# A change to a kernel

A Trainium2 kernel in raw Bass. Each change is traced through the code before it is run; then its result is given, and at the end why.

## The inputs

From the reference program:

~~~python
D_MODEL = 1024
BATCH = 1
SEQ = 256
DEPTH = 2
GRID_W = 64
CTX_LEN = 256
EPS = 1e-6
A_HEADS = 4
A_HEAD_DIM = 128
A_WIDTH = A_HEADS * A_HEAD_DIM
SHORT_CONV_W = 5
DELTA_CHUNK = 64
B_Q_HEADS = 8
B_KV_HEADS = 2
B_HEAD_DIM = 64
B_GROUP = B_Q_HEADS // B_KV_HEADS
B_WIDTH = B_Q_HEADS * B_HEAD_DIM
B_KV_WIDTH = B_KV_HEADS * B_HEAD_DIM
ROPE_AXIS_PAIRS = B_HEAD_DIM // 4
ROPE_THETA = 10000.0
Q_BLOCK = 128
OFF_Z_A = 3 * A_WIDTH
OFF_BA_A = OFF_Z_A + A_WIDTH
OFF_Q_B = OFF_BA_A + 4 * A_HEADS
OFF_K_B = OFF_Q_B + B_WIDTH
OFF_V_B = OFF_K_B + B_KV_WIDTH
HYB_IN_WIDTH = OFF_V_B + B_KV_WIDTH
MIX_WIDTH = A_WIDTH + B_WIDTH
CONF_WIDTH = D_MODEL
CONF_KERNEL = 31
FFN_HIDDEN = ((8 * D_MODEL + 3 * 256 - 1) // (3 * 256)) * 256
N_EVEN = (DEPTH + 1) // 2
N_ODD = DEPTH // 2
F32 = jnp.float32
DEPTH_2 = 1
CHUNK = 64
S5_WIDTH = 512
S5_GROUP = 16
S5_GROUPS = S5_WIDTH // S5_GROUP
S5_STATE = 64
CONV_WIDTH = 512
CONV_K = 3
ATTN_HEADS = 8
HEAD_DIM = 64
N_BRANCH = 3
def setup_inputs(seed=0):
    out = dict(first_inputs(seed))
    for name, value in second_inputs(seed + 1).items():
        if name != "x":
            out[name + "_2"] = value
    return out
def setup_inputs(seed=0):
    import zlib
    import numpy as np
    out = dict(_drawn_inputs(seed))
    spreads = {}
    factors = {'hyb_out_norm': 9.218,
     'hyb_q_norm': 8.0,
     'hyb_k_norm': 8.0,
     'conf_b_in': 6.629,
     'conf_dw_b': 4.382,
     'conf_ln_b': 7.177,
     'conf_b_out': 4.943,
     'b_gate_2': 8.0,
     's5_a_re_2': 64.0,
     's5_a_im_2': 34.496,
     's5_log_dt_2': 37.712,
     's5_b_re_2': 46.912,
     's5_b_im_2': 48.6,
     's5_c_re_2': 48.84,
     's5_c_im_2': 48.08}
    for name, (base, spread) in spreads.items():
        noise = np.random.default_rng([zlib.crc32(name.encode()), seed]).standard_normal(out[name].shape)
        drawn = base * np.exp(spread * noise) if base else spread * noise
        out[name] = __import__('jax').numpy.asarray(drawn.astype(out[name].dtype))
    for name, factor in factors.items():
        out[name] = (out[name] * factor).astype(out[name].dtype)
    return out
~~~

## The kernel

This version passes the check below. Parts that the changes do not touch are left out, as marked.

~~~python
from contextlib import ExitStack
import numpy as np
import concourse.bass as bass
from concourse import mybir
F32 = mybir.dt.float32
BF16 = mybir.dt.bfloat16
ALU = mybir.AluOpType
ACT = mybir.ActivationFunctionType
AXX = mybir.AxisListType.X
P = 128
D = 1024
T = 256
KT = D // P
TT = T // P
# ... lines 15 to 20 left out
FFN_H = 2816
NF = FFN_H // P
NF2 = 4 * D // P
HYB_T = 1296
HYB_TC = HYB_T // 4
CTX_T = 272
V2C = 260
BIG = 1.0e30
LEVELS = 7
S5T = 16
HALF_PI = float(np.pi / 2)
PI = float(np.float32(np.pi))
# ... lines 33 to 52 stand in the diff
    ("conf_ln_g", 8), ("conf_ln_b", 8), ("hyb_conv", 12 * CONV_A), ("g_pre_mix_2", 8),
# ... lines 54 to 61 left out
def offsets(table):
    at, out = 0, {}
# ... lines 64 to 67 left out
COL_AT, NCOLS = offsets(COLS)
ROW_AT, NROWS = offsets(ROWS)
# ... lines 70 to 97 left out
        self.engine, self.sem, self.n = engine, sem, 0
    def mark(self, ins):
        self.n += 1
        ins.then_inc(self.sem, 1)
    def sync(self):
        self.engine.wait_ge(self.sem, self.n)
# ... lines 104 to 115 left out
USE = {}
def take_y(name):
    before = BANKS.n[4:7]
    USE[name] = BANKS.take(7), before
# ... lines 120 to 135 left out
for _l in range(1, LEVELS):
# ... lines 137 to 187 left out
USE["row", 5] = BANKS.turn(2, (2, 3))
# ... lines 189 to 217 stand in the diff
def build(nc, w, cols_in, rows_in, consts_in, b_out_in, c_bd_in, glu_in, b_in, x_in, ctx_in, out):
    ctx = ExitStack()
    with ctx:
        def sb(name, n, dt=F32):
            return ctx.enter_context(nc.sbuf_tensor(name, [P, n], dt))
        def sem(name):
            return ctx.enter_context(nc.semaphore(name))
        def view(t, at, *dims):
            n = int(np.prod(dims))
            v = t[:, at:at + n]
            if len(dims) == 2:
                return v.rearrange("p (a b) -> p a b", a=dims[0])
            if len(dims) == 3:
                return v.rearrange("p (a b c) -> p a b c", a=dims[0], b=dims[1])
            return v
        def bc_in(ap, n):
            return ap.unsqueeze(2).to_broadcast([ap.shape[0], ap.shape[1], n])
        def bc_out(ap, n):
            return ap.unsqueeze(1).to_broadcast([ap.shape[0], n, ap.shape[1]])
# ... lines 237 to 241 left out
        aT_t = sb("aT", KT * 2 * T)
        aT = view(aT_t, 0, KT, 2 * T)
# ... lines 244 to 248 left out
        arena = sb("arena", 16384)
        tok_t = sb("tok", TT * (HYB_T - 512) + TT * CTX_T)
        z_t = sb("z", TT * 512)
        o_t = sb("o", 1024)
        yT_t = sb("yT", KT * T)
# ... lines 254 to 256 left out
        cond = sb("cond", 16)
        mod_t = sb("mod", 2 * 96)
# ... lines 259 to 263 left out
        psum = ctx.enter_context(nc.psum_tensor("psum", [P, 8 * 512], F32))
        def bank(use):
            b = use[0] if isinstance(use, tuple) else use
            return psum[:, 512 * b:512 * b + 512]
        Y = psum[:, 2048:4096].rearrange("p (t n) -> p t n", t=TT)
        def slot(c):
            s = c % SLOTS
            return ring[:, s * SLOT:(s + 1) * SLOT]
        def col(name):
            at, n = COL_AT[name]
            return cols[:, at:at + n]
        def row(name):
            at, n = ROW_AT[name]
            return rows[:, at:at + n]
# ... lines 278 to 283 stand in the diff
        sin_t = const("sin").rearrange("p (t n) -> p t n", t=TT)
# ... lines 285 to 309 left out
        X = view(arena, 0, 8, 512)
        XT = view(arena, 4096, 8, 512)
# ... lines 312 to 340 left out
        cu = view(arena, 0, KT, T + CONF_K - 1)
        cc = view(arena, 2304, KT, T)
# ... lines 343 to 349 stand in the diff
        bank_free = [sem(f"bank_free{b}") for b in range(8)]
# ... lines 351 to 356 stand in the diff
        mod_ready = sem("mod_ready")
# ... lines 358 to 375 left out
        ln_sd, ln_x, conf_out = sem("ln_sd"), sem("ln_x"), sem("conf_out")
# ... lines 377 to 383 stand in the diff
        fa_mx, fa_exp, fa_norm, fa_half = sem("fa_mx"), sem("fa_exp"), sem("fa_norm"), sem("fa_half")
        gates_ready, merged = sem("gates_ready"), sem("merged")
        uT, q2T, k2T = (view(arena, 1024 * n, 4, T) for n in range(3))
        v2 = view(arena, 3072, TT, 2 * V2C)
# ... lines 388 to 392 left out
        bbd = view(arena, 7208, 2, 4, P)
# ... lines 394 to 400 left out
        etab = view(rowbc, 0, 2, 2, T)
        s5_m1, s5_m2 = diag[:, 0:512], diag[:, 512:1024]
        s5_wt, s5_zt = nrm_t[:, 0:512], nrm_t[:, 512:1024]
        s5_n1, s5_n2 = nrm_t[:, 1024:1536], nrm_t[:, 1536:2048]
        s_ri = view(z_t, 0, 2, 2, T)
# ... lines 406 to 426 left out
        def wait_full(eng, use):
            eng.wait_ge(bank_full[use[0]], use[1] + 1)
        def wait_read(eng, use):
            eng.wait_ge(bank_free[use[0]], use[1] + 1)
        def filled(ins, use):
            ins.then_inc(bank_full[use[0]], 1)
        def freed(ins, use):
# ... lines 434 to 467 stand in the diff
            sp.wait_ge(stored, 16 * TT)
        @block.tensor
        def _(pe):
            mm = nc.tensor.matmul
            def wait_ring(c, i=0):
                pe.wait_ge(ring_ready[c % SLOTS], 16 * (c // SLOTS + 1) + 16 * i)
# ... lines 474 to 478 left out
            def norm(i):
                pe.wait_ge(norm_x, 2 * (i + 1))
                src = ybuf if i == 0 else nrm
                for kp, use in enumerate(USE[f"norm{i}"]):
                    transposes(use, [src[:, t, k * P:(k + 1) * P]
                                     for k in (2 * kp, 2 * kp + 1) for t in range(TT)])
# ... lines 485 to 501 stand in the diff
                              weights[:, k * P:(k + 1) * P], rhs(k), start=(k == 0), stop=(k == KT - 1))
                return last
# ... lines 504 to 508 left out
            def wait_y(p):
# ... lines 510 to 512 left out
                for q, count in enumerate(before):
                    if count:
                        pe.wait_ge(bank_free[4 + q], count)
            def out_rows(c0, lhs, p, wait=None, bias=False):
# ... lines 517 to 522 left out
                for c in range(4):
                    wait_ring(c0 + c)
                    for kk in range(2):
# ... lines 526 to 528 left out
                        for t in range(TT):
                            for half in range(2):
                                at = kk * D + half * 512
# ... lines 532 to 538 left out
            def ffn(name, n, p, gated):
                c0, uses, at_out = FIRST[name], USE[name], (2 if gated else 1) * D
# ... lines 541 to 555 left out
                def block_out(c, use, parity, i=0, stop=False):
# ... lines 557 to 564 left out
                    else:
                        last.then_inc(ring_used, 1)
# ... lines 567 to 571 left out
                with pe.Fori(0, turns) as i:
                    for q in range(SLOTS):
                        j = 2 + q
                        block_in(c0 + j, uses[j], i)
                        block_out(c0 + j - 1, uses[j - 1], (j - 1) % 2, i)
                for j in range(2 + SLOTS * turns, n):
# ... lines 578 to 610 stand in the diff
            transposes(USE["att_qk"][2], [kctx[:, 0, :], kctx[:, 1, :], rot_a[:, 0, 512:640], rot_a[:, 1, 512:640]])
# ... lines 612 to 651 left out
            for n in range(6):
                wait_read(pe, USE["to_tok"][n])
                src = ktok[:, n, :] if n < 4 else qtok[:, n - 4, :]
# ... lines 655 to 911 left out
        def _(act):
# ... lines 913 to 921 left out
            def norm_stats(i):
                src = ybuf if i == 0 else h
                for t in range(TT):
                    if i == 0:
                        act.wait_ge(ctx_loaded, 16)
                    elif i == 1:
                        act.wait_ge(x_loaded, 16)
                    else:
                        act.wait_ge(h_ready, 2 * (i - 2) + t + 1)
                    fn(nrm[:, t, :], src[:, t, :], ACT.Square,
                       accum_out=nss[:, 2 * i + t:2 * i + t + 1]).then_inc(norm_ss, 1)
                act.wait_ge(norm_ms, i + 1)
                fn(nsd[:, 2 * i:2 * i + 2], nms[:, 2 * i:2 * i + 2], ACT.Sqrt).then_inc(norm_sd, 1)
            def norm_evac(i):
                at = T if i == 0 else 0
                for kp in (1, 3):
                    use = USE[f"norm{i}"][kp]
                    wait_full(act, use)
                    for j in range(2):
                        k = 2 * kp + j
                        last = fn(aT[:, k, at:at + T], bank(use)[:, j * T:(j + 1) * T], ACT.Identity,
                                  scale=ngain[:, i, k:k + 1], bias=nshift[:, i, k:k + 1])
                    freed(last, use)
            def row_copy(p):
                for half, use in enumerate(USE["row", p]):
                    wait_full(act, use)
                    freed(fn(rowbc[:, half * 512:half * 512 + 512], bank(use), ACT.Copy), use)
            def post_stats(p):
                use = USE["y", p][0]
                wait_full(act, use)
                for t in range(TT):
                    fn(ybuf[:, t, :], Y[:, t, :], ACT.Square,
                       accum_out=pss[:, 2 * p + t:2 * p + t + 1]).then_inc(post_ss, 1)
                act.wait_ge(post_ms, p + 1)
                fn(psd[:, 2 * p:2 * p + 2], pms[:, 2 * p:2 * p + 2], ACT.Sqrt).then_inc(post_sd, 1)
            def ffn(name, n, func, stage):
                uses = USE[name]
                def one(j, i=0):
                    act.wait_ge(bank_full[uses[j][0]], uses[j][1] + 1 + i)
                    if j >= 2:
                        act.wait_ge(bank_free[uses[j - 2][0]], uses[j - 2][1] + 1 + i)
                    fn(sg[:, j % 2, :], bank(uses[j])[:, 0:T], func).then_inc(act_on, 1)
                for j in range(2):
                    one(j)
                turns = (n - 2) // SLOTS
                with act.Fori(0, turns) as i:
                    for q in range(SLOTS):
                        one(2 + q, i)
                for j in range(2 + SLOTS * turns, n):
                    one(j)
# ... lines 972 to 1056 left out
            for n, use in enumerate(USE["to_feat"]):
                wait_full(act, use)
                dst = kT[:, n // 2, :, (n % 2) * P:(n % 2 + 1) * P] if n < 4 else qT[:, :, (n - 4) * P:(n - 3) * P]
# ... lines 1060 to 1085 left out
            row_copy(0)
            post_stats(0)
# ... lines 1088 to 1093 stand in the diff
            norm_stats(3)
            norm_evac(3)
            for c in range(8):
                use = USE["conf_i"][c]
                wait_full(act, use)
                if c >= 2:
                    wait_read(act, USE["conf_i"][c - 2])
                fn(csig[:, c % 2, :], bank(use)[:, T:2 * T], ACT.Sigmoid,
                   bias=col("conf_b_in")[:, 8 + c:9 + c]).then_inc(csig_ready, 1)
            for k in range(KT):
                act.wait_ge(ln_x, k + 1)
                fn(csq[:, k, :], cc[:, k, :], ACT.Square).then_inc(csq_done, 1)
            wait_read(act, USE["ln"][1])
            fn(crs, crs, ACT.Sqrt).then_inc(ln_sd, 1)
            for k in range(KT):
# ... lines 1109 to 1134 stand in the diff
            act.wait_ge(half_ready, 1)
            act.wait_ge(s5_arg, 1)
            fn(sin_h, phi, ACT.Sin, scale=PI).then_inc(s5_trig, 1)
            fn(cos_h, s5_b, ACT.Sin, scale=-PI, bias=halfpi[:, :]).then_inc(s5_trig, 1)
# ... lines 1139 to 1144 stand in the diff
            def rest():
                for b, use in enumerate(USE["in_b"]):
# ... lines 1147 to 1167 left out
            for n in range(NATT + 5):
                if n < NATT:
# ... lines 1170 to 1174 left out
                    width = (t + 1) * P
# ... lines 1176 to 1196 left out
            wait_read(act, USE["in_g"][23])
# ... lines 1198 to 1207 left out
        def _(dve):
            v = nc.vector
# ... lines 1210 to 1221 stand in the diff
                if layer == 0:
                    todo.append((0, 0, "g_mix_pre", 1))
# ... lines 1224 to 1228 left out
                if layer == 0:
# ... lines 1230 to 1232 left out
                    for p, name in ((4, "g_post_mix_2"), (5, "g_post_mlp_2")):
# ... lines 1234 to 1239 stand in the diff
                dve.wait_ge(norm_ss, 2 * (i + 1))
                mean_eps(nms[:, 2 * i:2 * i + 2], nss[:, 2 * i:2 * i + 2], D).then_inc(norm_ms, 1)
                dve.wait_ge(norm_sd, i + 1)
                ch(v.reciprocal(nrs[:, 2 * i:2 * i + 2], nsd[:, 2 * i:2 * i + 2]))
                src, dst = (ybuf, ybuf) if i == 0 else (h, nrm)
                if i == 1:
                    dve.wait_ge(x_loaded, 16)
                for t in range(TT):
                    ts(dst[:, t, :], src[:, t, :], nrs[:, 2 * i + t:2 * i + t + 1], None, ALU.mult).then_inc(norm_x, 1)
            def norm_evac(i):
                at = T if i == 0 else 0
                for kp in (0, 2):
                    use = USE[f"norm{i}"][kp]
                    wait_full(dve, use)
                    for j in range(2):
                        k = 2 * kp + j
                        last = ts(aT[:, k, at:at + T], bank(use)[:, j * T:(j + 1) * T],
                                  ngain[:, i, k:k + 1], nshift[:, i, k:k + 1], ALU.mult, ALU.add)
                    freed(last, use)
            def row_diag(p):
                if p:
                    wait_full(dve, USE["row", p - 1][1])
                tt(view(diag, 0, KT, P), bc_out(ident, KT), bc_in(pcol[:, p, :], P), ALU.mult).then_inc(diag_ready, 1)
            def post(p):
# ... lines 1264 to 1270 left out
                for t in range(TT):
# ... lines 1272 to 1277 left out
                    tt(h[:, t, :], h[:, t, :], ybuf[:, t, :], ALU.add).then_inc(h_ready, 1)
            def ffn(name, n, base, second):
                uses, used = USE[name], used_before(name)
                def one(j, i=0):
                    dve.wait_ge(act_on, base + j + 1 + SLOTS * i)
                    if j >= 2:
                        dve.wait_ge(ring_used, used + j - 1 + SLOTS * i)
                    freed(tt(hT[:, j % 2, :], sg[:, j % 2, :], bank(uses[j])[:, second:second + T], ALU.mult), uses[j])
                for j in range(2):
                    one(j)
                turns = (n - 2) // SLOTS
                with dve.Fori(0, turns) as i:
                    for q in range(SLOTS):
                        one(2 + q, i)
                for j in range(2 + SLOTS * turns, n):
# ... lines 1293 to 1298 stand in the diff
            norm_scale(1)
# ... lines 1300 to 1305 stand in the diff
                for b in range(4 * grp, 4 * grp + 4):
                    wait_read(dve, USE["hyb_f"][b])
                    ch.mark(ts(cv[:, b, 0:n, :], cin[:, b, 0:n, 0:T], taps[:, b, 0:1], None, ALU.mult))
                for k in range(1, CONV_A):
                    ch.sync()
                    for b in range(4 * grp, 4 * grp + 4):
                        last = stt(cv[:, b, 0:n, :], cin[:, b, 0:n, k:k + T], taps[:, b, k:k + 1], cv[:, b, 0:n, :], ALU.mult, ALU.add)
# ... lines 1313 to 1318 stand in the diff
            ch.sync()
# ... lines 1320 to 1323 left out
            def att_scale(n):
                wait_read(dve, USE["att_s"][n])
                ch(v.reciprocal(att_inv[:, n:n + 1], att_sum[:, n:n + 1]))
                ts(att_p[:, n % 3, :], att_p[:, n % 3, :], att_inv[:, n:n + 1], None, ALU.mult).then_inc(att_norm, 1)
            for n in range(NATT):
# ... lines 1329 to 1331 left out
                ts(att_max[:, n:n + 1], att_max[:, n:n + 1], -(AHD ** -0.5), None, ALU.mult).then_inc(att_mx, 1)
# ... lines 1333 to 1343 left out
            for n in range(6):
                use = USE["to_tok"][n]
                dst = ktok[:, n, :] if n < 4 else qtok[:, n - 4, :]
# ... lines 1347 to 1476 left out
            for k in range(KT):
                tt(cc[:, k, :], cc[:, k, :], crs, ALU.subtract).then_inc(ln_x, 1)
            use = USE["ln"][1]
            wait_full(dve, use)
            freed(mean_eps(crs, bank(use)[:, 0:T], D), use)
            dve.wait_ge(ln_sd, 1)
# ... lines 1483 to 1496 stand in the diff
            tt(s5_a, lam_re, dt, ALU.mult).then_inc(s5_par, 1)
# ... lines 1498 to 1506 left out
            stt(s5_b, phi, -1.0, phi, ALU.mult, ALU.max).then_inc(s5_arg, 1)
# ... lines 1508 to 1550 left out
            ch.mark(tt(hg(w1), hg(bi), bc_in(co_im, 16), ALU.mult))
# ... lines 1552 to 1558 stand in the diff
                    dst = bbd[r, part, :, :].rearrange("p a (q g e) -> p (a q) g e", q=4, g=2)[:, :, g2, :]
                    ch.mark(tt(dst, hg(x)[r], hg(y)[r], op))
            dve.wait_ge(s5_trig, 4)
            f2, f3 = trig_tmp[:, 2, :], trig_tmp[:, 3, :]
            ch.mark(stt(small_trig[:, 1, :, :].rearrange("p i t -> p (i t)"), f2, 2.0, f3, ALU.mult, ALU.mult))
# ... lines 1564 to 1569 stand in the diff
            stt(lf_a, lf_z, -1.0, lf_z, ALU.mult, ALU.max).then_inc(logf_in, 1)
            dve.wait_ge(logf_sp, 1)
            stt(logf, lf_z, 0.0, lf_a, ALU.min, ALU.subtract).then_inc(logf_ready, 1)
# ... lines 1573 to 1576 left out
            for n in range(4):
# ... lines 1578 to 1580 left out
                tt(quad(cdiag[:, n % 2, :]), bc_out(ident, 4), bc_in(cumq[:, kt, h0:h0 + 4], P), ALU.mult).then_inc(cdiag_ready, 1)
# ... lines 1582 to 1586 left out
                freed(tt(ck1[:, h0:h0 + 4, kt * P:(kt + 1) * P], b3, bc_in(cumq[:, 1, h0:h0 + 4], P), ALU.subtract), use)
            for i in range(S5T):
# ... lines 1589 to 1614 stand in the diff
# ... lines 1615 to 1620 left out
            def fa_scale(n):
                width = (n % 2 + 1) * P
                dve.wait_ge(fa_exp, n + 1)
                ch(v.reciprocal(fa_inv[:, n:n + 1], fa_sum[:, n:n + 1]))
                ts(fa_p[:, n % 3, 0:width], fa_p[:, n % 3, 0:width], fa_inv[:, n:n + 1], None, ALU.mult).then_inc(fa_norm, 1)
            dve.wait_ge(masked, 4)
            for n in range(NATT):
                a, t = n // 2, n % 2
                width = (t + 1) * P
# ... lines 1630 to 1636 left out
                ch(v.reduce_max(fa_max[:, n:n + 1], fa_p[:, n % 3, 0:width], axis=AXX))
                ts(fa_max[:, n:n + 1], fa_max[:, n:n + 1], -1.0, None, ALU.mult).then_inc(fa_mx, 1)
# ... lines 1639 to 1644 stand in the diff
            for b in range(4):
# ... lines 1646 to 1678 left out
        def _(pool):
            gp = nc.gpsimd
# ... lines 1681 to 1691 left out
            for st in range(4):
                src = ptok[:, st, 768:784] if st < 2 else pctx[:, st - 2, 256:272]
# ... lines 1694 to 1743 left out
            for level in range(1, LEVELS):
                for n in range(8):
                    if level > 1:
                        wait_full(pool, USE["q", level - 1][n])
                    tt(quad(BP[:, n, :]), quad(UT[:, n, :]), bc_out(levels[:, n // 4, level, :], NH), ALU.mult).then_inc(blocks_ready, 1)
            wait_full(pool, USE["q", LEVELS - 1][7])
            for s in range(3):
                for d in range(2):
                    st = ORDER[d][s]
                    if s:
                        wait_full(pool, USE["ds", s - 1, d])
                    tt(quad(kt_st[:, d, :]), quad(ktok[:, st, :]), bc_in(etail[:, st, 4 * d:4 * d + 4], P), ALU.mult).then_inc(ktail_ready, 1)
# ... lines 1756 to 1766 stand in the diff
                kt, h0 = n // 2, 4 * (n % 2)
# ... lines 1768 to 1778 stand in the diff
                    ch.mark(tt(grid(etmp[:, 1, :]), bc_in(y[0], 16), bc_out(y[1], 16), ALU.mult))
                    ch.sync()
                    last = tt(etab[:, i % 2, out_at, :], etmp[:, 0, :], etmp[:, 1, :], op)
# ... lines 1782 to 1802 stand in the diff
        nb = wt.shape[1] // P
        x = wt.reshape(KT, P, nb, P).transpose(2, 1, 0, 3).reshape(nb // per, per, P, D)
        return x.transpose(0, 2, 1, 3).reshape(nb // per, P, per * D)
# ... lines 1806 to 1808 left out
    def by_columns(wt, width):
        n = wt.shape[1] // width
        return wt.reshape(KT, P, n, width).transpose(2, 1, 0, 3).reshape(n, P, KT * width)
    def cols_of(x):
# ... lines 1813 to 1819 stand in the diff
# ... lines 1820 to 1839 left out
    cond = np.stack([cols_of(a["c"][0]), cols_of(a["c_ctx"])], 2).reshape(P, 16)
# ... lines 1841 to 1884 left out
    at = {k: nc.dram_tensor(f"in_{k}", x.shape, F32, kind="ExternalInput").ap() for k, x in arrays.items()}
# ... lines 1886 to 1890 left out
~~~

## The check

Each version is built for the chip and then run in the instruction-level simulator with its race detector on. The run must end, and the outputs must be finite and agree with the reference within bounds. A version can fail by a data race, a semaphore race, a deadlock, NaN or inf, wrong values, a read of memory that it has not written, or a refusal by the build. The simulator fills memory that was never written with NaN and refuses most reads of bytes that still belong to an earlier tile.

## Change 1, to the kernel above

~~~diff
--- before.py
+++ after.py
@@ -33,20 +33,26 @@
 TWO_PI = float(2 * np.pi)
 TWO_PI_PARTS = [6.28125, 0.0019350051879882812, float(2 * np.pi - 6.28125 - 0.0019350051879882812)]
 ROUND = 12582912.0
+MOD_C = 384
+NMOD = 6 * D // MOD_C
+MOD_CTX = 6
+MOD0_PE = (0, 2, 4, 9, 13)
+SUMS = {key: n for n, key in enumerate([(0, j) for j in range(NMOD) if j not in MOD0_PE]
+                                       + [(1, j) for j in range(NMOD)])}
 STREAM = [
-    ("mod0", 16, 3072), ("hyb_f", 4, 3072), ("hyb_t", 4, 8 * HYB_TC), ("mod1", 16, 3072),
+    ("mod0", NMOD, 8 * MOD_C), ("hyb_f", 4, 3072), ("hyb_t", 4, 8 * HYB_TC), ("mod1", NMOD, 8 * MOD_C),
     ("hyb_o", 4, 2048), ("ffn0", NF, 3072), ("conf_i", 8, 2048), ("conf_o", 4, 2048),
     ("ffn1", NF, 3072), ("in_a", 4, 3072), ("in_v", 2, 8 * V2C), ("in_b", 4, 3072),
     ("in_g", 8, 3072), ("branch", 4, 3072), ("out2", 4, 2048), ("ff", NF2, 2048),
 ]
 SLOTS = 4
 SLOT = 3072
-FIRST = {}
-_n = 0
-for _name, _chunks, _ in STREAM:
-    FIRST[_name] = _n
-    _n += _chunks
-CHUNKS = _n
+ORDERED = [("mod0", _j) for _j in range(NMOD)]
+for _j in range(8):
+    ORDERED += [("hyb_f", _j) if _j < 4 else ("hyb_t", _j - 4), ("mod1", 2 * _j), ("mod1", 2 * _j + 1)]
+ORDERED += [(_name, _j) for _name, _chunks, _ in STREAM[4:] for _j in range(_chunks)]
+CHUNK = {key: _n for _n, key in enumerate(ORDERED)}
+FIRST = {_name: CHUNK[_name, 0] for _name, _, _ in STREAM}
 COLS = [
     ("cond", 16), ("b_mod", 96), ("g_mix_pre", 16), ("g_mix_post", 16), ("g_ffn_pre", 16),
     ("g_ffn_post", 16), ("conf_b_in", 16), ("conf_dw_w", 8 * CONF_K), ("conf_dw_b", 8),
@@ -189,29 +195,32 @@
 USE["ff"] = BANKS.turn(NF2)
 take_y(("y", 5))
 DONE = []
+CHUNKS_OF = {_name: _chunks for _name, _chunks, _ in STREAM}
 _used = 0
-for _name, _chunks, _ in STREAM:
-    for _j in range(_chunks):
-        if _name in ("hyb_f", "in_a", "in_b", "in_g"):
-            _u = USE[_name][3 * _j + 2]
-        elif _name == "hyb_t":
-            _u = USE[_name][9 if _j == 3 else 2 * _j + 1]
-        elif _name == "in_v":
-            _u = USE[_name][2 * _j + 1]
-        elif _name == "conf_i":
-            _u = USE[_name][_j]
-        elif _name == "branch":
-            _u = USE[_name][4 * _j + 3]
-        elif not _name.startswith("mod") and _j == _chunks - 1:
-            _u = USE["y", {"hyb_o": 0, "ffn0": 1, "conf_o": 2, "ffn1": 3, "out2": 4, "ff": 5}[_name]][0]
-        else:
-            _u = None
-        if _u is None:
-            _used += 1
-            DONE.append(("used", _used))
-        else:
-            DONE.append((_u[0], _u[1] + 1))
-MOD_DONE = [DONE[FIRST[f"mod{_l}"] + 15][1] for _l in range(2)]
+for _name, _j in ORDERED:
+    _chunks = CHUNKS_OF[_name]
+    if _name in ("mod0", "mod1") and (int(_name[3]), _j) in SUMS:
+        DONE.append(("sums", SUMS[int(_name[3]), _j] + 1))
+        continue
+    if _name in ("hyb_f", "in_a", "in_b", "in_g"):
+        _u = USE[_name][3 * _j + 2]
+    elif _name == "hyb_t":
+        _u = USE[_name][9 if _j == 3 else 2 * _j + 1]
+    elif _name == "in_v":
+        _u = USE[_name][2 * _j + 1]
+    elif _name == "conf_i":
+        _u = USE[_name][_j]
+    elif _name == "branch":
+        _u = USE[_name][4 * _j + 3]
+    elif _j == _chunks - 1:
+        _u = USE["y", {"hyb_o": 0, "ffn0": 1, "conf_o": 2, "ffn1": 3, "out2": 4, "ff": 5}[_name]][0]
+    else:
+        _u = None
+    if _u is None:
+        _used += 1
+        DONE.append(("used", _used))
+    else:
+        DONE.append((_u[0], _u[1] + 1))
 def used_before(name):
     return max([n for s, n in DONE[:FIRST[name]] if s == "used"], default=0)
 ORDER = ((2, 3, 0, 1), (3, 2, 1, 0))
@@ -278,6 +287,7 @@
         def const(name):
             at, n = CONST_AT[name]
             return consts[:, at:at + n]
+        macs, macs_ctx = view(yT_t, 0, 4, MOD_C), view(z_t, 0, 2, MOD_C)
         ident, ones = const("ident"), const("ones")
         levels = const("levels").rearrange("p (d l n) -> p d l n", d=2, l=LEVELS)
         cos_t = const("cos").rearrange("p (t n) -> p t n", t=TT)
@@ -343,7 +353,7 @@
         csq = view(arena, 4352, KT, T)
         csig = view(arena, 6400, 2, T)
         crs = arena[:, 6912:6912 + T]
-        cout = view(arena, 7424, KT, T)
+        cout = csq
         ring_ready = [sem(f"ring_ready{s}") for s in range(SLOTS)]
         ring_used = sem("ring_used")
         bank_full = [sem(f"bank_full{b}") for b in range(8)]
@@ -351,6 +361,9 @@
         x_loaded, ctx_loaded = sem("x_loaded"), sem("ctx_loaded")
         cols_loaded, consts_loaded = sem("cols_loaded"), sem("consts_loaded")
         rows_loaded, late_loaded, brow_loaded = sem("rows_loaded"), sem("late_loaded"), sem("brow_loaded")
+        sums_ready = sem("sums_ready")
+        mac = sem("mac")
+        mod_mm = sem("mod_mm")
         cond_ready = sem("cond_ready")
         zeros_ready = sem("zeros_ready")
         margins = sem("margins")
@@ -377,7 +390,7 @@
         s5_par, s5_mag, s5_arg, s5_trig = sem("s5_par"), sem("s5_mag"), sem("s5_arg"), sem("s5_trig")
         bbar_ready, logf_in, logf_sp, logf_ready = sem("bbar_ready"), sem("logf_in"), sem("logf_sp"), sem("logf_ready")
         cdiag_ready, s5_tab, masked = sem("cdiag_ready"), sem("s5_tab"), sem("masked")
-        s5_w, s5_z, s5_n = sem("s5_w"), sem("s5_z"), sem("s5_n")
+        s5_n = sem("s5_n")
         s5_state, s5_part = sem("s5_state"), sem("s5_part")
         gelu_done, ya_done, yb_done = sem("gelu_done"), sem("ya_done"), sem("yb_done")
         half_ready = sem("half_ready")
@@ -434,34 +447,37 @@
             ins.then_inc(bank_free[use[0]], 1)
         @block.sync
         def _(sp):
-            for name, n, width in STREAM:
-                c0, src = FIRST[name], w[name]
-                def load(j, i=0):
-                    index = j + i
-                    part = src[j, :, :] if isinstance(i, int) else \
-                        src[bass.ds(index, 1), :, :].rearrange("a p n -> p (a n)")
-                    sp.dma_start(slot(c0 + j)[:, 0:width], part).then_inc(ring_ready[(c0 + j) % SLOTS], 16)
-                def wait_used(j, i=0):
-                    who, count = DONE[c0 + j - SLOTS]
-                    if who == "used":
-                        sp.wait_ge(ring_used, count + SLOTS * i)
+            def load(c, name, j, i=0):
+                width = w[name].shape[2]
+                part = w[name][j, :, :] if isinstance(i, int) else \
+                    w[name][bass.ds(j + i, 1), :, :].rearrange("a p n -> p (a n)")
+                sp.dma_start(slot(c)[:, 0:width], part).then_inc(ring_ready[c % SLOTS], 16)
+            def wait_used(c, i=0):
+                if c >= SLOTS:
+                    who, count = DONE[c - SLOTS]
+                    if who in ("used", "sums"):
+                        sp.wait_ge(ring_used if who == "used" else sums_ready, count + SLOTS * i)
                     else:
                         sp.wait_ge(bank_full[who], count + i)
+            for c in range(FIRST["hyb_o"]):
+                wait_used(c)
+                load(c, *ORDERED[c])
+            for name, n, _ in STREAM[4:]:
+                c0 = FIRST[name]
                 head = min(n, SLOTS)
                 for j in range(head):
-                    if c0 + j >= SLOTS:
-                        wait_used(j)
-                    load(j)
+                    wait_used(c0 + j)
+                    load(c0 + j, name, j)
                 turns = (n - head) // SLOTS
                 if turns > 1:
                     with sp.Fori(0, turns) as i:
                         for s in range(SLOTS):
-                            wait_used(head + s, i)
-                            load(head + s, SLOTS * i)
+                            wait_used(c0 + head + s, i)
+                            load(c0 + head + s, name, head + s, SLOTS * i)
                     head += turns * SLOTS
                 for j in range(head, n):
-                    wait_used(j)
-                    load(j)
+                    wait_used(c0 + j)
+                    load(c0 + j, name, j)
             for t in range(TT):
                 sp.wait_ge(h_ready, 10 + t + 1)
                 sp.dma_start(out[t * P:(t + 1) * P, :], h[:, t, :]).then_inc(stored, 16)
@@ -485,17 +501,25 @@
             def wait_aT(i):
                 for use in USE[f"norm{i}"]:
                     wait_read(pe, use)
-            def mod(layer):
-                c0 = FIRST[f"mod{layer}"]
-                with pe.Fori(0, 4) as i:
-                    for s in range(SLOTS):
-                        wait_ring(c0 + s, i)
-                        for b in range(3):
-                            for k in range(KT):
-                                last = mm(psum[:, bass.ds(2048 + 1024 + 512 * (1 - layer) + 24 * i + 6 * s + 2 * b, 2)],
-                                          slot(c0 + s)[:, (b * KT + k) * P:(b * KT + k + 1) * P],
-                                          cond[:, 2 * k:2 * k + 2], start=(k == 0), stop=(k == KT - 1))
-                        last.then_inc(ring_used, 1)
+            def mod(layer, j):
+                own = layer == 0 and j in MOD0_PE
+                c = CHUNK[f"mod{layer}", j]
+                if own:
+                    wait_ring(c)
+                else:
+                    n = SUMS[layer, j]
+                    pe.wait_ge(sums_ready, n + 1)
+                for b in range(3):
+                    at = 3584 - 512 * layer + 2 * (3 * j + b)
+                    if own:
+                        for k in range(KT):
+                            last = mm(psum[:, at:at + 2], slot(c)[:, k * MOD_C + b * P:k * MOD_C + (b + 1) * P],
+                                      cond[:, 2 * k:2 * k + 2], start=(k == 0), stop=(k == KT - 1))
+                        continue
+                    if layer == 0 and j < MOD_CTX:
+                        mm(psum[:, at + 1:at + 2], macs_ctx[:, n % 2, b * P:(b + 1) * P], ones[:, 0:1], start=True, stop=True)
+                    last = mm(psum[:, at:at + 1], macs[:, n % 4, b * P:(b + 1) * P], ones[:, 0:1], start=True, stop=True)
+                last.then_inc(ring_used if own else mod_mm, 1)
             def feature_block(use, weights, rhs, out_at=0):
                 for k in range(KT):
                     last = mm(bank(use)[:, out_at:out_at + rhs(k).shape[1]],
@@ -578,33 +602,47 @@
                     block_in(c0 + j, uses[j])
                     block_out(c0 + j - 1, uses[j - 1], (j - 1) % 2)
                 block_out(c0 + n - 1, uses[n - 1], (n - 1) % 2, 0, True)
+            pe.wait_ge(consts_loaded, 16)
             pe.wait_ge(cond_ready, 1)
-            mod(0)
-            pe.wait_ge(consts_loaded, 16)
+            held = []
+            for j in range(NMOD):
+                if j in MOD0_PE:
+                    mod(0, j)
+                else:
+                    held.append(j)
+                if len(held) > 1:
+                    mod(0, held.pop(0))
+            mod(0, held[0])
             norm(0)
             norm(1)
             wait_aT(0)
             wait_aT(1)
             for c in range(4):
-                wait_ring(FIRST["hyb_f"] + c)
+                wait_ring(CHUNK["hyb_f", c])
                 for b in range(3):
                     use = USE["hyb_f"][3 * c + b]
                     wait_free(pe, use)
                     width = 2 * T if 3 * c + b < 8 else T
-                    last = feature_block(use, slot(c)[:, b * D:(b + 1) * D], lambda k: aT[:, k, 0:width])
+                    last = feature_block(use, slot(CHUNK["hyb_f", c])[:, b * D:(b + 1) * D], lambda k: aT[:, k, 0:width])
                     filled(last, use)
+                if c:
+                    mod(1, 2 * c - 2)
+                    mod(1, 2 * c - 1)
             uses = iter(USE["hyb_t"])
             for c in range(4):
-                wait_ring(FIRST["hyb_t"] + c)
+                wait_ring(CHUNK["hyb_t", c])
                 for tile in range(TT if c < 3 else 2 * TT):
                     use = next(uses)
                     wait_free(pe, use)
-                    wt = slot(FIRST["hyb_t"] + c)
+                    wt = slot(CHUNK["hyb_t", c])
                     for k in range(KT):
                         last = mm(bank(use)[:, 0:HYB_TC], aT[:, k, tile * P:(tile + 1) * P],
                                   wt[:, k * HYB_TC:(k + 1) * HYB_TC], start=(k == 0), stop=(k == KT - 1))
                     filled(last, use)
-            mod(1)
+                mod(1, 2 * c + 6)
+                mod(1, 2 * c + 7)
+            mod(1, 14)
+            mod(1, 15)
             pe.wait_ge(att_rope, 1)
             for t in range(TT):
                 transposes(USE["att_qk"][t], [rot_a[:, t, m * P:(m + 1) * P] for m in range(4)])
@@ -1088,6 +1126,9 @@
             norm_stats(2)
             norm_evac(2)
             row_copy(1)
+            act.dma_start(tok_t[:, 1024:2048], c_bd_in).then_inc(late_loaded, 16)
+            act.dma_start(arena[:, 15400:15912], glu_in).then_inc(late_loaded, 16)
+            act.dma_start(arena[:, 12328:12840], b_in).then_inc(late_loaded, 16)
             act.dma_start(brow[0:1, :], b_out_in).then_inc(brow_loaded, 16)
             ffn("ffn0", NF, ACT.Silu, 0)
             post_stats(1)
@@ -1109,26 +1150,6 @@
                 act.wait_ge(csq_ready, k + 1)
                 fn(cout[:, k, :], csq[:, k, :], ACT.Silu, scale=col("conf_ln_g")[:, k:k + 1],
                    bias=col("conf_ln_b")[:, k:k + 1]).then_inc(conf_out, 1)
-            row_copy(2)
-            post_stats(2)
-            norm_stats(4)
-            norm_evac(4)
-            row_copy(3)
-            ffn("ffn1", NF, ACT.Silu, 2)
-            post_stats(3)
-            norm_stats(5)
-            act.dma_start(tok_t[:, 1024:2048], c_bd_in).then_inc(late_loaded, 16)
-            act.dma_start(arena[:, 15400:15912], glu_in).then_inc(late_loaded, 16)
-            act.dma_start(arena[:, 12328:12840], b_in).then_inc(late_loaded, 16)
-            norm_evac(5)
-            for b, use in enumerate(USE["in_a"]):
-                wait_full(act, use)
-                dst = (uT, q2T, k2T)[b // 4][:, b % 4, :]
-                freed(fn(dst, bank(use)[:, 0:T], ACT.Copy), use)
-            for n, use in enumerate(USE["in_v"]):
-                wait_full(act, use)
-                c, t = n // 2, n % 2
-                freed(fn(v2[:, t, c * V2C:(c + 1) * V2C], bank(use)[:, 0:V2C], ACT.Copy), use)
             fn(dt, col("log_dt"), ACT.Exp).then_inc(s5_mag, 1)
             act.wait_ge(s5_par, 1)
             fn(mag, s5_a, ACT.Exp).then_inc(s5_mag, 1)
@@ -1139,6 +1160,23 @@
             act.wait_ge(s5_arg, 2)
             fn(trig_tmp[:, 2, :], trig_tmp[:, 0, :], ACT.Sin, scale=PI).then_inc(s5_trig, 1)
             fn(trig_tmp[:, 3, :], trig_tmp[:, 1, :], ACT.Sin, scale=-PI, bias=halfpi[:, :]).then_inc(s5_trig, 1)
+            row_copy(2)
+            post_stats(2)
+            norm_stats(4)
+            norm_evac(4)
+            row_copy(3)
+            ffn("ffn1", NF, ACT.Silu, 2)
+            post_stats(3)
+            norm_stats(5)
+            norm_evac(5)
+            for b, use in enumerate(USE["in_a"]):
+                wait_full(act, use)
+                dst = (uT, q2T, k2T)[b // 4][:, b % 4, :]
+                freed(fn(dst, bank(use)[:, 0:T], ACT.Copy), use)
+            for n, use in enumerate(USE["in_v"]):
+                wait_full(act, use)
+                c, t = n // 2, n % 2
+                freed(fn(v2[:, t, c * V2C:(c + 1) * V2C], bank(use)[:, 0:V2C], ACT.Copy), use)
             act.wait_ge(logf_in, 1)
             ch(fn(lf_a, lf_a, ACT.Exp, scale=-1.0))
             fn(lf_a, lf_a, ACT.Ln, bias=1.0).then_inc(logf_sp, 1)
@@ -1210,12 +1248,15 @@
             tt, ts, stt = v.tensor_tensor, v.tensor_scalar, v.scalar_tensor_tensor
             ch = Chain(dve, dve_c)
             def mod(layer):
-                dve.wait_ge(ring_used, MOD_DONE[layer])
+                dve.wait_ge(mod_mm, SUMS[layer, NMOD - 1] + 1)
+                if layer == 0:
+                    dve.wait_ge(ring_used, len(MOD0_PE))
                 src = psum[:, 3584 - 512 * layer:3584 - 512 * layer + 96].rearrange("p (n c) -> p n c", c=2)
                 b = col("b_mod")[:, 48 * layer:48 * layer + 48]
                 m = modT[:, layer, :, :]
                 for c in range(2 if layer == 0 else 1):
-                    ch.mark(tt(m[:, :, c], src[:, :, c], b, ALU.add))
+                    n = 16 if c else 48
+                    ch.mark(tt(m[:, 0:n, c], src[:, 0:n, c], b[:, 0:n], ALU.add))
                 ch.sync()
                 gain = lambda name: col(name)[:, KT * layer:KT * layer + KT]
                 todo = [(1 + 2 * layer, 0, "g_mix_pre", 0), (2 + 2 * layer, 24, "g_ffn_pre", 0)]
@@ -1234,6 +1275,32 @@
                         ch.mark(v.tensor_copy(pcol[:, p, :], col(name)))
                 ch.sync()
                 v.memset(vtick[:, :], 0.0).then_inc(mod_ready, 1)
+            def mod_sums(layer, j):
+                c, n = CHUNK[f"mod{layer}", j], SUMS[layer, j]
+                dve.wait_ge(ring_ready[c % SLOTS], 16 * (c // SLOTS + 1))
+                if n >= 4:
+                    dve.wait_ge(mod_mm, n - 3)
+                todo = [(macs[:, n % 4, :], 0, MOD_C)]
+                if layer == 0 and j < MOD_CTX:
+                    todo.insert(0, (macs_ctx[:, n % 2, :], 1, MOD_C))
+                    if n >= 2:
+                        dve.wait_ge(mod_mm, n - 1)
+                for k in range(KT):
+                    for n, (dst, which, width) in enumerate(todo):
+                        part = slot(c)[:, k * MOD_C:(k + 1) * MOD_C]
+                        value = cond[:, 2 * k + which:2 * k + which + 1]
+                        if k == 0:
+                            ins = ts(dst, part, value, None, ALU.mult)
+                        else:
+                            ins = stt(dst, part, value, dst, ALU.mult, ALU.add)
+                        if (k, n) == (KT - 1, len(todo) - 1):
+                            ins.then_inc(sums_ready, 1)
+                        else:
+                            ins.then_inc(mac, 1)
+                            mac_n[0] += 1
+                    if k < KT - 1:
+                        dve.wait_ge(mac, mac_n[0])
+            mac_n = [0]
             def mean_eps(out, src, n):
                 return ts(out, src, 1.0 / n, EPS, ALU.mult, ALU.add)
             def norm_scale(i):
@@ -1293,6 +1360,10 @@
                     one(j)
             v.memset(zeros[:, :], 0.0).then_inc(zeros_ready, 1)
             dve.wait_ge(cols_loaded, 16)
+            dve.wait_ge(cond_ready, 1)
+            for j in range(NMOD):
+                if (0, j) in SUMS:
+                    mod_sums(0, j)
             mod(0)
             dve.wait_ge(ctx_loaded, 16)
             norm_scale(0)
@@ -1300,6 +1371,8 @@
             dve.wait_ge(consts_loaded, 16)
             norm_evac(0)
             norm_evac(1)
+            for j in range(8):
+                mod_sums(1, j)
             taps = col("hyb_conv").rearrange("p (b k) -> p b k", k=CONV_A)
             for grp in range(3):
                 n = 2 if grp < 2 else 1
@@ -1313,6 +1386,10 @@
                         if k < CONV_A - 1:
                             ch.mark(last)
                 last.then_inc(conv_done, 1)
+                for j in range(8 + 2 * grp, 10 + 2 * grp):
+                    mod_sums(1, j)
+            for j in range(14, NMOD):
+                mod_sums(1, j)
             dve.wait_ge(att_sq_ready, 4)
             ch.mark(v.reduce_sum(att_ss[:, 0:20], att_sq[:, 0:1280].rearrange("p (a b) -> p a b", b=AHD), axis=AXX))
             ch.mark(v.reduce_sum(att_ss[:, 20:24], att_sq[:, 1280:1536].rearrange("p (a b) -> p a b", b=AHD), axis=AXX))
@@ -1483,14 +1560,6 @@
             ch(v.reciprocal(crs, crs))
             for k in range(KT):
                 tt(csq[:, k, :], cc[:, k, :], crs, ALU.mult).then_inc(csq_ready, 1)
-            post(2)
-            norm_scale(4)
-            norm_evac(4)
-            row_diag(3)
-            ffn("ffn1", NF, NF, T)
-            post(3)
-            norm_scale(5)
-            norm_evac(5)
             dve.wait_ge(s5_mag, 1)
             ch(ts(lam_re, col("a_re"), -1e-4, None, ALU.min))
             ch.mark(tt(theta, col("a_im"), dt, ALU.mult))
@@ -1552,7 +1621,7 @@
             ch.mark(tt(hg(w2), hg(bi), bc_in(co_re, 16), ALU.mult))
             ch.mark(tt(hg(w3), hg(br), bc_in(co_im, 16), ALU.mult))
             ch.sync()
-            dve.wait_ge(margins, 3)
+            dve.wait_ge(margins, 2)
             for g2 in range(2):
                 r = slice(64 * g2, 64 * g2 + 64)
                 for part, (x, y, op) in enumerate(((w0, w1, ALU.subtract), (w2, w3, ALU.add))):
@@ -1564,6 +1633,14 @@
             ch(stt(small_trig[:, 0, :, :].rearrange("p i t -> p (i t)"), f2, -2.0, f2, ALU.mult, ALU.mult))
             ch(ts(small_trig[:, 0, :, :], small_trig[:, 0, :, :], 1.0, None, ALU.add))
             v.memset(vtick[:, :], 0.0).then_inc(bbar_ready, 1)
+            post(2)
+            norm_scale(4)
+            norm_evac(4)
+            row_diag(3)
+            ffn("ffn1", NF, NF, T)
+            post(3)
+            norm_scale(5)
+            norm_evac(5)
             for use in USE["in_v"][2:4]:
                 wait_read(dve, use)
             ch(tt(lf_z, v2[:, :, 512:520], bc_out(row("b_f"), TT), ALU.add))
@@ -1589,26 +1666,30 @@
                 use = USE["s5_u"][i]
                 dve.wait_ge(s5_tab, i + 1)
                 if i:
-                    dve.wait_ge(s5_w, i)
+                    dve.wait_ge(s5_state, i)
                 wait_full(dve, use)
                 two = lambda x: x.rearrange("p (c t) -> p c t", c=2)
                 ch.mark(tt(two(s5_m1), two(bank(use)), bc_out(etab[:, i % 2, 0, :], 2), ALU.mult))
                 freed(tt(two(s5_m2), two(bank(use)), bc_out(etab[:, i % 2, 1, :], 2), ALU.mult), use)
-                dve.wait_ge(s5_w, i + 1)
-                if i:
-                    dve.wait_ge(s5_n, i)
+                ch.sync()
+                wait_read(dve, use)
+                ch.mark(tt(s5_wt[:, 0:T], s5_m1[:, 0:T], s5_m2[:, T:2 * T], ALU.add))
+                ch(tt(s5_wt[:, T:2 * T], s5_m1[:, T:2 * T], s5_m2[:, 0:T], ALU.subtract))
                 r = mag[:, i:i + 1].to_broadcast([P, T])
                 for part in range(2):
-                    last = v.tensor_tensor_scan(s5_zt[:, part * T:(part + 1) * T], r, s5_wt[:, part * T:(part + 1) * T],
-                                                0.0, ALU.mult, ALU.add)
-                last.then_inc(s5_z, 1)
+                    ch.mark(v.tensor_tensor_scan(s5_zt[:, part * T:(part + 1) * T], r, s5_wt[:, part * T:(part + 1) * T],
+                                                 0.0, ALU.mult, ALU.add))
+                ch.sync()
+                ch.mark(tt(two(s5_n1), two(s5_zt), bc_out(etab[:, i % 2, 0, :], 2), ALU.mult))
+                tt(two(s5_n2), two(s5_zt), bc_out(etab[:, i % 2, 1, :], 2), ALU.mult).then_inc(s5_n, 1)
+                ch.sync()
                 dve.wait_ge(s5_n, i + 1)
                 if i >= 2:
                     if (i - 2) % 4 == 3:
                         wait_full(dve, USE["s5_y"][(i - 2) // 4])
                     else:
                         dve.wait_ge(s5_part, (i - 2) + 1 - (i - 2) // 4)
-                tt(s_ri[:, i % 2, 0, :], s5_n1[:, 0:T], s5_n2[:, T:2 * T], ALU.subtract)
+                ch.mark(tt(s_ri[:, i % 2, 0, :], s5_n1[:, 0:T], s5_n2[:, T:2 * T], ALU.subtract))
                 stt(s_ri[:, i % 2, 1, :], s5_n1[:, T:2 * T], -1.0, s5_n2[:, 0:T], ALU.mult, ALU.subtract).then_inc(s5_state, 1)
                 if i % 4 == 3:
                     blk = i // 4
@@ -1639,6 +1720,7 @@
                 if n:
                     fa_scale(n - 1)
             fa_scale(NATT - 1)
+            dve.wait_ge(margins, 3)
             for use in USE["in_b"]:
                 wait_read(dve, use)
             cw = col("conv_w_2").rearrange("p (b k) -> p b k", k=3)
@@ -1756,11 +1838,11 @@
             pool.wait_ge(h_ready, 4)
             ch.mark(gp.memset(cu[:, :, 0:15], 0.0))
             ch.mark(gp.memset(cu[:, :, T + 15:T + 30], 0.0))
+            ch.mark(gp.memset(bbd.rearrange("p a b c -> p (a b c)"), 0.0))
             ch.sync()
             gp.memset(tick[:, :], 0.0).then_inc(margins, 1)
             pool.wait_ge(h_ready, 6)
             ch.mark(gp.memset(cin2[:, :, 0:2], 0.0))
-            ch.mark(gp.memset(bbd.rearrange("p a b c -> p (a b c)"), 0.0))
             ch.sync()
             gp.memset(tick[:, :], 0.0).then_inc(margins, 1)
             for n in range(4):
@@ -1768,11 +1850,12 @@
                 wait_read(pool, USE["cum_k"][n])
                 dst = ck1[:, h0:h0 + 4, P:2 * P] if kt else ck0[:, h0:h0 + 4, :]
                 tt(dst, dst, bc_out(const("neg_b"), 4), ALU.subtract).then_inc(masked, 1)
-            pool.wait_ge(bbar_ready, 1)
             def tables(i):
                 grid = lambda x: x.rearrange("p (a b) -> p a b", a=16)
                 c_b, c_a = (small_trig[:, 0, i, at:at + 16] for at in (0, 16))
                 s_b, s_a = (small_trig[:, 1, i, at:at + 16] for at in (0, 16))
+                if i:
+                    pool.wait_ge(s5_tab, i)
                 for out_at, (x, y, op) in enumerate((((c_a, c_b), (s_a, s_b), ALU.subtract),
                                                      ((s_a, c_b), (c_a, s_b), ALU.add))):
                     ch.mark(tt(grid(etmp[:, 0, :]), bc_in(x[0], 16), bc_out(x[1], 16), ALU.mult))
@@ -1782,21 +1865,10 @@
                     if out_at == 0:
                         ch(last)
                 last.then_inc(s5_tab, 1)
-            tables(0)
             for i in range(S5T):
-                wait_read(pool, USE["s5_u"][i])
-                if i:
-                    pool.wait_ge(s5_z, i)
-                tt(s5_wt[:, 0:T], s5_m1[:, 0:T], s5_m2[:, T:2 * T], ALU.add)
-                tt(s5_wt[:, T:2 * T], s5_m1[:, T:2 * T], s5_m2[:, 0:T], ALU.subtract).then_inc(s5_w, 1)
-                if i + 1 < S5T:
-                    tables(i + 1)
-                pool.wait_ge(s5_z, i + 1)
-                if i:
-                    pool.wait_ge(s5_state, i)
-                two = lambda x: x.rearrange("p (c t) -> p c t", c=2)
-                tt(two(s5_n1), two(s5_zt), bc_out(etab[:, i % 2, 0, :], 2), ALU.mult)
-                tt(two(s5_n2), two(s5_zt), bc_out(etab[:, i % 2, 1, :], 2), ALU.mult).then_inc(s5_n, 1)
+                if i >= 2:
+                    pool.wait_ge(s5_n, i - 1)
+                tables(i)
 def lay_out(inputs):
     a = {k: np.asarray(x) for k, x in inputs.items()}
     def stationary(wt, per):
@@ -1813,7 +1885,7 @@
         return x.reshape(-1, P).T
     w = {}
     for layer in range(2):
-        w[f"mod{layer}"] = stationary(a["w_mod"][layer], 3)
+        w[f"mod{layer}"] = by_columns(a["w_mod"][layer], MOD_C)
         wi, wo = a["w_ffn_in"][layer], a["w_ffn_out"][layer]
         w[f"ffn{layer}"] = np.concatenate(
             [stationary(wi[:, :FFN_H], 1), stationary(wi[:, FFN_H:], 1), moving(wo, 1)], 2)
~~~

### Trace

**1. Hunks in order.**
- MOD_C, NMOD, SUMS, ORDERED, CHUNK: new ring order.
- DONE: gains kind "sums"; MOD_DONE goes.
- `macs` in yT_t, `macs_ctx` in z_t.
- `cout = csq`.
- Semaphores sums_ready, mac, mod_mm added; s5_w, s5_z removed.
- SP loader rewritten.
- PE `mod(layer, j)`, banks 7 and 6, interleaved with hyb_f and hyb_t.
- ACT: three late DMAs moved before ffn0; S5 activations moved before row_copy(2).
- DVE: mod_sums added, S5 parameters moved before post(2), margins 2 then 3.
- DVE and Pool: S5 loop arithmetic all on DVE, Pool builds tables only; bbd memset earlier; `bbar_ready` wait removed.
- Host layout by_columns.

**2. Ring numbering.** NMOD = 6144/384 = 16. Chunks 0..15 are mod0. hyb_f c sits at 16+3c, mod1 2c and 2c+1 at 17+3c and 18+3c, and hyb_t follows at 28, 31, 34, 37. FIRST["hyb_o"] is 40, equal to 16+4+4+16. Width is 8*384 = 3072 = SLOT. by_columns puts W[k*128+p, j*384+m] at column k*384+m, which both the PE slice `k * MOD_C + b * P` and the DVE slice read.

**3. Does each slot wait name its real reader?** Layer 0 SUMS covers j = 1,3,5,6,7,8,10,11,12,14,15 as n = 0..10; layer 1 is 11..26. Own chunks 0,2,4,9,13 give ring_used 1..5. PE reaches them in that order, and the held list emits 1,3,5,6,7,8,10,11,12,14 with 15 last, so mod_mm counts in SUMS order. Chunk 4 waits ring_used 1, chunk 5 waits sums_ready 1, chunk 20 (mod1 2) waits chunk 16 through bank_full. The ffn loops have both step counts right: `count + SLOTS * i` and `load(..., head + s, SLOTS * i)`.

**4. Sums buffers.** `for n, (dst, which, width) in enumerate(todo)` shadows n. Does this corrupt a slice? No: macs[:, n % 4] and the waits are evaluated earlier, and n is not used for them afterwards. n=4 waits mod_mm 1, so the reader of n=0 is done; n=26 waits 23, so n=22 is done. macs_ctx has n = 0,1,2 only, and n=2 waits mod_mm 1. The read-modify-write chain waits `mac` between values of k. At k=7 the ctx operation precedes the one carrying sums_ready; DVE is strict FIFO. The same-engine read-after-write between k steps has its semaphore wait.

**5. Context columns.** j<6 fills blocks 0..17 of the context column, the own chunks writing two columns. DVE reads `src[:, 0:n, c]` with n=16 for c=1. g_mix_pre at offset 0 with context needs shift and scale, 16 blocks. Nothing unwritten is read on printed lines.

**6. PSUM.** Own groups run k=0..7 without another group between, so a start clearing bank 7's bits breaks no open sum; the Trainium skill's PSUM page says start clears bits over the whole bank and not data. The sums matmuls are single start/stop ones. DVE reads bank 7 after mod_mm 11 and ring_used 5, and bank 6 after mod_mm 27. Does hyb_f or hyb_t use bank 6 while mod(1, j) writes it? The allocation lines are left out. The earlier mod(1) wrote bank 6 right behind hyb_t with no bank wait, which suggests the bank was kept apart, but this is not proof.

**7. Deadlock in the interleave.** DVE sums j=0..3 of layer 1 need mod_mm 8..11, supplied by layer 0. j=4 needs 12, mod(1,0), after hyb_f 1. j=7 needs mod(1,3), after hyb_f 2. j=8,9 need mod(1,4),(1,5), after hyb_f 3. j=10,11 need (1,6),(1,7), after hyb_t 0. j=12,13 need those after hyb_t 1, and j=14,15 those after hyb_t 2. In the other direction, hyb_f2 (22) waits sum of mod1 1; hyb_t0 (28) waits mod1 5; hyb_t2 (34) waits mod1 9; hyb_t3 (37) waits mod1 11, behind conv groups 0 and 1, which need hyb_f evacuation only. There is no printed cycle. ACT's evacuation order is left out.

**8. macs in yT_t, macs_ctx in z_t.** 1536 of 2048 words and 768 of 1024. macs_ctx is last read before norm(0) on PE, and hyb_t output comes after. mod(1,15) is issued on PE before the attention transposes, and matmuls complete in order, so a writer of yT depending on attention output follows. Other views of yT_t are not printed.

**9. cout = csq.** ACT reads csq[:, k] after csq_ready k+1 and writes the same range elementwise. The squares were already summed, since DVE waits the full ln bank before writing csq. This empties 7424..9472.

**10. bbd zero moved.** bbd is 7208..8232; crs ends at 7168 and csq at 6400. The memset waits h_ready 4 and is followed by a synced tick giving margins 2; DVE waits margins 2 before filling bbd. cin2 is cleared at h_ready 6, and `dve.wait_ge(margins, 3)` now stands before the in_b work.

**11. Moved S5 parameters.** ACT and DVE keep matching order: conf_out, dt, s5_par, trig on ACT; csq_ready, s5_mag 1, through s5_trig 4 on DVE, then post(2) on both. Nothing in that block waits on post(2) visibly. The late DMAs go at row_copy(1), after the hybrid layer's output, one to tok_t 1024..2048 and two to arena 12328..12840 and 15400..15912, above the printed conformer ranges. The homes of small_trig, mag and the w temporaries, which must survive or avoid ffn1, norms 4 and 5 and row_diag(3), are left out.

**12. Removed `pool.wait_ge(bbar_ready, 1)`.** Can tables(0) read small_trig early? Pool first passes `wait_read(pool, USE["cum_k"][n])`, and cum_k is freed by DVE in `freed(tt(ck1...` after bbar_ready and post(3) in its program. small_trig was completed with ch() beforehand. That also orders etab writes after the rowbc readers in post(3). Closed.

**13. S5 loop.** i=0: s5_tab 1, m1 and m2, ch.sync plus wait_read cover both, wt marked and synced, scans marked and synced, n1 covered by ch.sync and n2 by s5_n 1, then s_ri. i=1: s5_state 1 protects n1/n2 and m. i=2: Pool waits s5_n 1 before rewriting etab slot 0, whose last read was n2 of i=0. i=15: Pool waits s5_n 14, DVE waits s5_tab 16. In `tables`, `s5_tab, i` orders etmp reuse. No remaining wait names s5_w or s5_z.

**14. Weighing.** No fault is met on printed lines. The riskiest new access is Pool's small_trig read without bbar_ready, closed by the cum_k wait. What stays uncertain is aliasing in unprinted views and bank 6 during hyb. The forecast is a pass; a data race would be the likeliest failure.

Verdict before the run: it passes the check (chance of passing: 77 in 100).

### Result

The version passed the check.

## Why change 1 passed

A near version deadlocked:

~~~text
DeadlockException: Deadlock detected!
simulate(): machine quiescent with 46 timeline(s) still parked — deadlock:
  core 0 I-4190: parked on SemWait { wait: SyncWait { sync_type: semaphore, id: 136, ant_name: Some("norm_ms"), wait_mode: sem_ge_imm, wait_value: Some(1), wait_reg: None }, receive_overhead_ns: 8 }
  core 0 I-526: parked on SemWait { wait: SyncWait { sync_type: semaphore, id: 101, ant_name: Some("ring_ready1"), wait_mode: sem_ge_imm, wait_value: Some(48), wait_reg: None }, receive_overhead_ns: 29 }
[cut]
~~~

From that version to this one:

~~~diff
--- before.py
+++ after.py
@@ -48,5 +48,4 @@
 SLOTS = 4
 SLOT = 3072
-MIXED = ("hyb_f", "hyb_t", "mod1")
 ORDERED = [("mod0", _j) for _j in range(NMOD)]
 for _j in range(8):
@@ -461,12 +460,9 @@
                     else:
                         sp.wait_ge(bank_full[who], count + i)
-            for name, n, _ in STREAM:
+            for c in range(FIRST["hyb_o"]):
+                wait_used(c)
+                load(c, *ORDERED[c])
+            for name, n, _ in STREAM[4:]:
                 c0 = FIRST[name]
-                if name in MIXED:
-                    if name == MIXED[0]:
-                        for c in range(c0, FIRST["hyb_o"]):
-                            wait_used(c)
-                            load(c, *ORDERED[c])
-                    continue
                 head = min(n, SLOTS)
                 for j in range(head):
~~~

The most fragile place is the SP loader's wait for slots. mod0 has 16 chunks, and their consumers alternate irregularly between PE (`ring_used`, chunks 0, 2, 4, 9, 13) and DVE (`sums_ready`). A rolled loop that adds `SLOTS * i` to one count is right only if the same consumer finishes four chunks per trip.

The near version skipped only the names in `MIXED`, so mod0 fell into the rolled branch: head 4, turns 3. Trip 0 asks for used 1, sums 1, used 2, sums 2, all reachable. Trip 1 makes chunk 8 wait for `ring_used` 1+4 = 5. The real `DONE[4]` is used 3, and the fifth increment needs chunk 13, not yet loaded.

The message fits: PE pops mod(0, 7), then waits for chunk 9, which is slot 1, 16*(9//4+1) = 48 on `ring_ready1`. ACT waits for `norm_ms` 1, which DVE gives only after `mod(0)`; DVE's own wait, likely on chunk 8, is cut.

Here `for c in range(FIRST["hyb_o"])` with `wait_used(c)` and no `i` makes each of chunks 4 to 39 wait on its own entry, `DONE[c - SLOTS]`; chunks 0 to 3 need no wait. The remaining rolled loops, over `STREAM[4:]`, meet only evenly counted streams. The rule comes from the code.

On a chip. No chip run of this version is shown, and a pass in the simulator leaves that open.

The trace in hindsight. The forecast was right. Step 3 decided it: it matched slot waits to their readers, PE's order to `SUMS`, and the ffn loops' step. It did not mention that the first 40 chunks are loaded unrolled, which is what keeps the irregular mod0 counts right, so its closure of the ring is incomplete. Step 6 guessed at bank 6 from the earlier placement of mod(1), and steps 7, 8 and 11 left evacuation order and aliases to unprinted lines. The pass settles these doubts for the simulator only.

To carry over. When a change splits a stream's chunks between two consumers with separate counters, recompute the wait of every rolled loader trip as base plus step times i, and compare it with the per-chunk table, beginning at the second trip.
